# A change to a kernel

A Trainium2 kernel in Tile. Each change is traced through the code before it is run; then its result is given, and at the end why.

## The inputs

From the reference program:

~~~python
D_MODEL = 1024
BATCH = 1
SEQ = 512
DEPTH = 2
RWKV_WIDTH = D_MODEL // 2
RWKV_HEAD_DIM = 64
RWKV_HEADS = RWKV_WIDTH // RWKV_HEAD_DIM
W_LORA = 64
A_LORA = 64
G_LORA = 128
RWKV_PROJ = 3 * RWKV_WIDTH + W_LORA + A_LORA + G_LORA
RWKV_NORM_EPS = 64e-5
POOL_WINDOWS = (2, 4, 8, 16)
POOL_GROUPS = len(POOL_WINDOWS)
POOL_WIDTH = D_MODEL // 2
POOL_GROUP_DIM = POOL_WIDTH // POOL_GROUPS
EVEN_PROJ = RWKV_PROJ + POOL_WIDTH
CONV_CHANNELS = D_MODEL // 2
CONV_WIDTH = 31
RET_WIDTH = D_MODEL // 2
RET_HEAD_DIM = 64
RET_HEADS = RET_WIDTH // RET_HEAD_DIM
RET_CHUNK = 128
ROPE_BASE = 10000.0
ODD_PROJ = 2 * CONV_CHANNELS + 4 * RET_WIDTH
MIX_WIDTH = D_MODEL
MOE_GROUPS = 4
EXPERTS_PER_GROUP = 8
N_EXPERTS = MOE_GROUPS * EXPERTS_PER_GROUP
TOP_K_IN_GROUP = 2
D_EXPERT = 128
ALPHA = (2.0 * DEPTH) ** 0.25
BETA = (8.0 * DEPTH) ** -0.25
LN_EPS = 1e-5
kernel_name = "hybrid_rwkv7_pool_conformer_retention_hmoe"
_first_inputs = setup_inputs
~~~

The reference program's inputs, by name, type and shape:

~~~text
x: float32 [1, 512, 1024]
ev_w_in: float32 [1, 1024, 2304]
ev_mu: float32 [1, 1792]
ev_w0: float32 [1, 512]
ev_w2: float32 [1, 64, 512]
ev_a0: float32 [1, 512]
ev_a2: float32 [1, 64, 512]
ev_g2: float32 [1, 128, 512]
ev_k_k: float32 [1, 512]
ev_k_a: float32 [1, 512]
ev_r_k: float32 [1, 8, 64]
ev_lnx_g: float32 [1, 512]
ev_lnx_b: float32 [1, 512]
ev_pool_w: float32 [1, 4, 128, 128]
ev_pool_scale: float32 [1, 512]
ev_w_out: float32 [1, 1024, 1024]
od_w_in: float32 [1, 1024, 3072]
od_conv_w: float32 [1, 31, 512]
od_conv_b: float32 [1, 512]
od_cln_g: float32 [1, 512]
od_cln_b: float32 [1, 512]
od_gn_g: float32 [1, 512]
od_gn_b: float32 [1, 512]
od_w_out: float32 [1, 1024, 1024]
ln_mix_g: float32 [2, 1024]
ln_mix_b: float32 [2, 1024]
rg_w: float32 [2, 1024, 4]
rg_b: float32 [2, 4]
re_w: float32 [2, 1024, 32]
re_b: float32 [2, 32]
e_w1: float32 [2, 32, 1024, 128]
e_w3: float32 [2, 32, 1024, 128]
e_w2: float32 [2, 32, 128, 1024]
ln_ffn_g: float32 [2, 1024]
ln_ffn_b: float32 [2, 1024]
~~~

## The kernel

This version passes the check below. Parts that the changes do not touch are left out, as marked.

~~~python
import math
from contextlib import ExitStack
import concourse.bass as bass
import concourse.tile as tile
from concourse import mybir
from concourse.masks import make_identity
from concourse._compat import with_exitstack
F32 = mybir.dt.float32
F32R = mybir.dt.float32r
BF16 = mybir.dt.bfloat16
I32 = mybir.dt.int32
AF = mybir.ActivationFunctionType
OP = mybir.AluOpType
AX = mybir.AxisListType
PSUM = bass.MemoryType.PSUM
DRAM = bass.MemoryType.DRAM
D = 1024
S = 512
NT = S // 128
KT = D // 128
ALPHA = 4.0 ** 0.25
LN_EPS = 1e-5
# ... lines 23 to 25 left out
class Flow:
# ... lines 27 to 32 left out
        self.done = set()
        self.columns, self.warm = {}, {0: False}
        self.pe, self.V, self.A, self.G, self.D = (
            Flow.Engine(self, n, e) for n, e in (("PE", nc.tensor), ("V", nc.vector), ("A", nc.scalar), ("G", nc.gpsimd),
                                                 ("D", nc.sync)))
# ... lines 38 to 69 left out
    def note(self, e, op, args, kw, r):
# ... lines 71 to 79 left out
        if k not in self.made:
            n, ring = self.enter(out.tensor)
            bufs = out.tensor.bufs or out.tensor.tag_meta.bufs
# ... lines 83 to 90 left out
        ready = t1 + (2.0 if d == "D" else 0.0)
# ... lines 92 to 97 left out
    def enter(self, tensor):
        ring = self.rings.setdefault(tensor.tag, [])
        if tensor.name not in self.place:
            self.place[tensor.name] = len(ring)
            ring.append(tensor.name)
        return self.place[tensor.name], ring
# ... lines 104 to 118 left out
    def at(self, v, e):
        t, s = self.made.get(v.tensor.name, (0.0, "D"))
# ... lines 121 to 123 left out
    def wait(self, *keys):
        while not set(keys) <= self.done:
            yield None
    def take(self, pool, shape, name, bufs):
        taken = self.rooms.setdefault(name, [])
        while len(taken) >= bufs and not taken[-bufs]:
            yield None
        t = pool.tile(shape, F32, name=name)
        self.enter(t.tensor)
        taken.append(False)
        self.version += 1
        return t, (taken, len(taken) - 1)
    def give(self, room):
        room[0][room[1]] = True
        self.version += 1
    def run(self, streams):
        state = [[g, None] for g in streams]
        for st in state:
            st[1] = next(st[0])
        while state:
            best, moved = None, False
            k, part = divmod(self.free["PE"], self.TICK)
            short = self.columns.get(k, 0.0) < self.enough * self.lead * part / self.TICK
            for st in sorted(state, key=lambda st: not (short and st[0].__name__ == "dense")):
                while st[1] is None:
                    n = len(self.done), self.version
                    try:
                        st[1] = next(st[0])
                    except StopIteration:
                        state.remove(st)
                        moved = True
                        break
                    if st[1] is None and n == (len(self.done), self.version):
                        break
                    moved = True
                if st[1] is None:
                    continue
                e, needs = st[1]
                t = max([self.free[e]] + [self.at(v, e) for v in needs])
                if best is None or t < best[0] - self.slack:
                    best = t, st
            if best is None:
                if not moved:
                    raise RuntimeError("every stream is blocked")
                continue
            st = best[1]
            self.cur = st[0].__name__
            try:
                st[1] = next(st[0])
            except StopIteration:
                state.remove(st)
def run_streams(main, fill, ratio):
    t, credit = 0.0, 0.0
    ready = {id(g): 0.0 for g in main + fill}
    main, fill = list(main), list(fill)
    def step(group, force):
        nonlocal t
        for g in list(group):
            while ready[id(g)] <= t or force:
# ... lines 183 to 190 left out
                ready[id(g)] = t + r[1]
                return r[0]
        return None
    while main or fill:
        order = ((main, 1), (fill, 0)) if credit <= 0 else ((fill, 0), (main, 1))
        for group, m in order:
# ... lines 197 to 200 left out
        else:
            later = [ready[id(g)] for g in main + fill if ready[id(g)] > t]
# ... lines 203 to 208 left out
class Kernel:
    def __init__(self, ctx, tc, a, out, dbg=None):
        self.ctx, self.tc, self.nc, self.a, self.out, self.dbg = ctx, tc, tc.nc, a, out, dbg or {}
# ... lines 212 to 217 left out
    def setup(self):
        nc, a = self.nc, self.a
        cp = self.ctx.enter_context(self.tc.tile_pool(name="cp", bufs=1))
        self.cp = cp
        self.ident = cp.tile([128, 128], F32, name="ident")
        make_identity(nc, self.ident)
        self.x = cp.tile([128, NT, D], F32, name="x")
        self.nhalf = cp.tile([128, 1], F32, name="nhalf")
        nc.vector.memset(self.nhalf, -0.5)
        self.ones = cp.tile([128, 1], F32, name="ones")
        nc.vector.memset(self.ones, 1.0)
# ... lines 229 to 234 stand in the diff
        return t
    def x_room(self):
        t = [self.xp.tile([128, 4, S], F32R, name=f"x{n}") for n in range(4)]
        return t[:2], t[2:]
    def split(self, hi, lo, src, eng=None):
        nc = self.nc
        nc.scalar.copy(hi, src)
        (eng or nc.vector).tensor_tensor(lo, src, hi.bitcast(F32), op=OP.subtract)
    def mixer0(self):
        nc, tc, a = self.nc, self.tc, self.a
        flow = self.flow = Flow(nc)
        V, G, A, PE = flow.V, flow.G, flow.A, flow.pe
        mm = PE.matmul
        H2 = (0, 64)
        ctx = ExitStack()
        with ctx:
            enter = ctx.enter_context
            sp = enter(tc.tile_pool(name="m0", bufs=1))
            wp = enter(tc.tile_pool(name="w0", bufs=2))
            rp = enter(tc.tile_pool(name="r0", bufs=1))
            dp = enter(tc.tile_pool(name="d0", bufs=2))
            zp = enter(tc.tile_pool(name="z0", bufs=1))
            pp = enter(tc.tile_pool(name="pp", bufs=2, space=PSUM))
            pm = enter(tc.tile_pool(name="pm", bufs=2, space=PSUM))
            pi = enter(tc.tile_pool(name="pi", bufs=2, space=PSUM))
            py = enter(tc.tile_pool(name="py", bufs=1, space=PSUM))
            if MANUAL:
                enter(tc.manual_schedule())
# ... lines 263 to 266 left out
            order = [12, 4, 0, 13, 8, 5, 1, 9, 14, 6, 2, 10, 15, 7, 3, 11, 16, 17]
            items = [(W, 0, KT, 128 * ti, 128) for ti in order]
            items += [(Wo, k, 2, 512 * h, 512) for k in (4, 6, 0) for h in range(2)] + [(Wo, k, 1, 0, D) for k in (2, 3)]
# ... lines 270 to 289 left out
            flow.made[self.x.tensor.name] = 2.5, "D"
            fetch(0)
            mu = self.cols(sp, a["ev_mu"][0], 14, "mu")
            w0 = self.cols(sp, a["ev_w0"][0], 4, "w0")
            a0 = self.cols(sp, a["ev_a0"][0], 4, "a0")
            kk = self.cols(sp, a["ev_k_k"][0], 4, "kk")
# ... lines 296 to 300 left out
            lg = sp.tile([128, 4, 128], F32, name="lg")
# ... lines 302 to 331 left out
            V.tensor_scalar(omu, mu, -1.0, 1.0, op0=OP.mult, op1=OP.add)
# ... lines 333 to 335 left out
            V.tensor_scalar(nkk, kk, -1.0, None, op0=OP.mult)
# ... lines 337 to 339 left out
            done, wait = flow.done, flow.wait
            c8 = lambda t: t.rearrange("p (c t) -> p c t", t=64)
            bank = lambda pool, shape, name: flow.take(pool, [128] + shape, name, 2)
            def weights():
                for n in range(len(items)):
                    if n >= 2:
                        yield from wait(("wdone", n - 2))
                    halved[n] = yield from halve(raws.pop(n), V, "V")
                    done.add(("w", n))
                    fetch(n + 2)
            units = []
            def unit(parts):
                n = len(units)
                if n >= 2:
                    yield from wait(("read", n - 2))
                ps = None
                for k, (lhs, rhs) in enumerate(parts):
                    yield "PE", (lhs[0], lhs[1], rhs[0], rhs[1])
                    if ps is None:
                        ps = pp.tile([128, S], F32, name="pp")
                        units.append(ps)
                    for i, j in ((0, 0), (0, 1), (1, 0)):
                        mm(ps, lhs[i], rhs[j], start=k == 0 and i + j == 0, stop=k == len(parts) - 1 and i == 1)
                done.add(("unit", n))
            def dense():
                n = 0
                for n, ti in enumerate(order):
                    yield from wait(("w", n))
# ... lines 368 to 374 stand in the diff
                        n += 1
                        yield from wait(("w", n), *keys)
                        wt = halved.pop(n)
                        for t in range(NT):
                            ts = slice(128 * t, 128 * t + 128)
                            yield from unit([([q[:, k0 + k, ts] if m is pT else q[k][:, ts] for q in m],
                                              [w[:, k, :] for w in wt]) for k in range(2)])
                        done.add(("wdone", n))
                yield from wait(("w", n + 1), ("w", n + 2), ("o", 2), ("o", 3))
                wts = [halved.pop(n + 1 + k) for k in range(2)]
                for t in range(NT):
                    ts = slice(128 * t, 128 * t + 128)
                    for h in range(2):
                        yield from unit([([q[2 + k][:, ts] for q in yT], [w[:, 0, 512 * h:512 * h + 512] for w in wts[k]])
                                         for k in range(2)])
            def evacuate():
                n = 0
                for n, ti in enumerate(order):
                    yield from wait(("unit", n))
                    ps = units[n]
                    i = ti % 4
                    if ti >= 14:
                        if ti > 14:
                            yield from wait(("pooled", ti - 15))
                        yield "A", (ps,)
                        u = zp.tile([128, 16 + S], F32, name="pu")
                        G.memset(u[:, :16], 0.0)
                        A.copy(u[:, 16:], ps)
                        z[ti] = u
                    else:
                        if ti < 12 and i:
                            yield from wait(("v", i - 1) if ti // 4 == 2 else ("prep", i - 1))
                        yield "A", (ps,)
                        t = (zp if ti < 12 else sp).tile([128, S], F32, name=("zr", "zk", "zv", f"z{ti}")[ti // 4])
                        A.activation(t, ps, AF.Identity, scale=omu[:, ti:ti + 1])
                        yield "V", (t,)
                        V.scalar_tensor_tensor(t[:, 1:], ps[:, :S - 1], mu[:, ti:ti + 1], t[:, 1:], op0=OP.mult, op1=OP.add)
                        if ti == 12:
                            yield "A", (t,)
                            A.activation(t[:64], t[:64], AF.Tanh)
                        if ti == 13:
                            yield "A", (t,)
                            A.activation(t, t, AF.Sigmoid)
                        z[ti] = t
                    done.add(("z", ti))
                    done.add(("read", n))
                for scale in (ALPHA, 1.0, 1.0, 1.0):
                    for q in range(2 * NT):
                        n += 1
                        yield from wait(("unit", n))
                        t, h = (q % NT, q // NT) if n < len(order) + 6 * NT else (q // 2, q % 2)
                        yield "V", (units[n],)
# ... lines 427 to 432 stand in the diff
                f(ps)
                yield e, (ps,)
                return ps, room
            def small(lhsT, rhs):
                return product((lhsT, rhs), [S], lambda ps: mm(ps, lhsT, rhs, start=True, stop=True), "A")
            def head_sums(src):
                def f(ps):
                    for c in range(4):
                        mm(ps[:, c], src[:, 128 * c:128 * c + 128], hsel, start=True, stop=True)
                return product((src,), [4, 2], f, "V")
            def prep():
                for i in range(4):
                    ci = slice(128 * i, 128 * i + 128)
                    yield from wait(("z", 12))
                    if i:
                        yield from wait(("side", i - 1), ("G", i - 1))
                    if i >= 2:
                        yield from wait(("in", i - 2), ("o", i - 2))
                    ps, room = yield from small(wa2[:64, ci], z[12][:64])
                    sg = zp.tile([128, S], F32, name="sg")
                    A.activation(sg, ps, AF.Sigmoid, bias=w0[:, i:i + 1])
                    flow.give(room)
# ... lines 455 to 459 left out
                    A.activation(av, ps, AF.Sigmoid, bias=a0[:, i:i + 1])
                    flow.give(room)
# ... lines 462 to 464 left out
                    A.activation(pe[:, :, 1:], c8(cum), AF.Exp, scale=-EM05)
                    yield "A", (cum,)
                    pn = zp.tile([128, S], F32, name="pn")
                    A.activation(pn, cum, AF.Exp, scale=EM05)
                    pcol = dp.tile([128, 8], F32, name="pcol")
# ... lines 470 to 475 left out
                    yield from wait(("z", 4 + i))
# ... lines 477 to 485 left out
                    yield from wait(("z", i))
# ... lines 487 to 510 left out
                    yield from wait(("z", 13))
# ... lines 512 to 535 left out
            def solve():
                for i in range(4):
                    yield from wait(("ab", i))
                    if i >= 2:
                        yield from wait(("y", i - 2))
                    d = pre[i]
                    ar, b8, n2 = d["ar"], c8(d["bt"]), d["n2"]
                    by = d["by"] = dp.tile([128, 2, 4, 2, 64], F32, name="by")
                    lt, T, Tt = [], [], []
# ... lines 545 to 561 left out
                    for g in range(2):
                        yield "V", (lt[g],)
                        Tt.append(rp.tile([128, 4, 64], F32, name=f"Tt{g}"))
                        T.append(rp.tile([128, 4, 64], F32, name=f"T{g}"))
# ... lines 566 to 592 left out
                    yield from wait(("side", i))
# ... lines 594 to 636 left out
            def side():
                for i in range(4):
                    yield from wait(("ab", i))
                    if i >= 2:
                        yield from wait(("y", i - 2), ("o", i - 2))
                    if i:
                        yield from wait(("in", i - 1))
                    d = pre[i]
                    ar, n2 = d["ar"], d["n2"]
                    def turned(src, e):
                        def f(ps):
                            for c in range(4):
                                PE.transpose(ps[:, c], src(c), self.ident)
# ... lines 650 to 657 left out
                    yield from wait(("G", i))
# ... lines 659 to 662 left out
                    yield from wait(("z", 8 + i))
# ... lines 664 to 668 left out
                    yield from wait(("prep", i))
# ... lines 670 to 683 left out
                    def f(ps):
                        for h in range(2):
                            within(ps[:, h], lambda c: lk[:, h, c], lambda c: vt[:, c, h])
# ... lines 687 to 697 left out
            def states():
                for i in range(4):
                    yield from wait(("in", i))
                    if i:
                        yield from wait(("norm", i - 1))
                    d = pre[i]
                    M, R, N, by, yv, vt, wu, pcol = (d[n] for n in ("M", "R", "N", "by", "yv", "vt", "wu", "pcol"))
                    psy = d["psy"] = py.tile([128, 2, 512], F32, name="py")
                    ph = [psy[:, h, :256].rearrange("p (c v) -> p c v", v=64) for h in range(2)]
                    Sa = rp.tile([128, 8, 64], F32, name="Sa")
                    yield "PE", (yv, vt)
                    for h in range(2):
                        for c in range(4):
                            for p in H2:
                                mm(ph[h][p:p + 64, c], yv[p:p + 64, h, c], vt[p:p + 64, c, h], start=not c, stop=False,
                                   skip_group_check=True)
                    for h in range(2):
                        yield "PE", (by, wu[h])
                        for c in range(4):
                            for p in H2:
                                mm(ph[h][p:p + 64, c], by[p:p + 64, h, c, 1], wu[h][p:p + 64, c, 1], start=False, stop=False,
                                   skip_group_check=True)
                    St = N[:, 0, 0]
                    for c in range(1, 8):
                        if c < 7:
                            ps, room = yield from bank(pm, [64], "pm")
                            yield "PE", (St,)
                            for h in H2:
                                mm(ps[h:h + 64], M[h:h + 64, c // 2, c % 2], St[h:h + 64], start=True, stop=True)
                            Sn = Sa[:, c + 1]
                            V.scalar_tensor_tensor(Sn, ps, pcol[:, c:c + 1], N[:, c // 2, c % 2], op0=OP.mult, op1=OP.add)
                            flow.give(room)
                        d["S", c] = St
                        St = Sn
                    for c in (1, 0, 2, 3):
                        yield "PE", (Sa,)
                        for s in range(2):
                            for h in range(2):
                                p = h ^ s
                                if c + p:
                                    i0, o0 = H2[h], H2[p]
                                    mm(ph[h][o0:o0 + 64, c], R[i0:i0 + 64, c, p], d["S", 2 * c + p][i0:i0 + 64], start=False,
                                       stop=c == 3, skip_group_check=True)
                    d["ph"] = psy[:, :, :256].rearrange("p h (c v) -> p h c v", v=64)
                    done.add(("y", i))
            def heads():
                for i in range(4):
                    yield from wait(("y", i), ("gv", i))
                    d = pre.pop(i)
                    ph, bv, gv = (d[n] for n in ("ph", "bv", "gv"))
                    st = rp.tile([128, 2, 4, 6], F32, name="bst")
                    mv = rp.tile([128, 2, 4, 2], F32, name="bmv")
# ... lines 750 to 757 left out
                    rs = rp.tile([128, 2, 4], F32, name="rs")
# ... lines 759 to 771 left out
                    def f(ps):
                        for c in range(4):
                            PE.transpose(ps[:, c], yf[:, c], self.ident)
# ... lines 775 to 777 left out
                    flow.give(room)
                    if i == 2:
                        yield from wait("x^T")
                        room = self.xp.tile([128, 2, 2, S], F32R, name="x0")
# ... lines 782 to 784 left out
                    A.copy(yT[0][i], yg)
                    e = "V" if i == 3 else "G"
                    yield e, (yT[0][i],)
                    (V if i == 3 else G).tensor_tensor(yT[1][i], yg, yT[0][i].bitcast(F32), op=OP.subtract)
                    done.add(("o", i))
            def pools():
                for g in range(4):
                    yield from wait(("z", 14 + g))
                    u = s = z[14 + g]
                    for b in range(g + 1):
                        yield "G", (s,)
                        s2 = zp.tile([128, 16 + S], F32, name=f"ps{b % 2}")
                        m = 1 << b
                        G.memset(s2[:, :16], 0.0)
                        G.tensor_tensor(s2[:, 16:], s[:, 16:], s[:, 16 - m:16 + S - m], op=OP.add)
                        s = s2
                    yield "V", (s,)
                    pl = zp.tile([128, S], F32, name="pl", tag=f"ps{(g + 1) % 2}")
                    V.scalar_tensor_tensor(pl, s[:, 16:], 1.0 / (2 << g), u[:, 16:], op0=OP.mult, op1=OP.subtract)
                    fx = zp.tile([128, 16], F32, name="fx")
                    V.tensor_tensor(fx, s[:, 16:32], invc[:, g, :], op=OP.mult)
                    V.tensor_tensor(pl[:, :16], fx, u[:, 16:32], op=OP.subtract)
                    ps, room = yield from small(pw[:, g, :], pl)
                    yp = zp.tile([128, S], F32, name="yp", tag="pu")
                    A.activation(yp, ps, AF.Copy, scale=psc[:, g:g + 1])
                    flow.give(room)
                    yield "A", (yp,)
                    A.copy(pT[0][:, g, :], yp)
                    yield "G", (pT[0],)
# ... lines 814 to 820 stand in the diff
        mm = nc.tensor.matmul
        ctx = ExitStack()
        with ctx:
            enter = ctx.enter_context
            wp = enter(tc.tile_pool(name="w1", bufs=2))
            bp = enter(tc.tile_pool(name="b1", bufs=2))
            sp = enter(tc.tile_pool(name="m1", bufs=1))
            pp = enter(tc.tile_pool(name="pp1", bufs=2, space=PSUM))
            ptp = enter(tc.tile_pool(name="pt1", bufs=2, space=PSUM))
            psc = enter(tc.tile_pool(name="ps1", bufs=2, space=PSUM))
            pre = enter(tc.tile_pool(name="pr1", bufs=1, space=PSUM))
            W, Wo = a["od_w_in"][0], a["od_w_out"][0]
            items = [(W, 0, KT, ((512 + 128 * i, 128), (128 * i, 128))) for i in range(4)]
            items += [(W, 0, KT, ((1024 + 256 * i, 256),)) for i in range(8)]
            items += [(Wo, r, 4, ((c, 512),)) for r in (0, 4) for c in (0, 512)]
            raws, halved = {}, {}
            def fetch(n):
                if n < len(items):
                    w, r, nk, cols = items[n]
                    raws[n] = wp.tile([128, nk, sum(m for _, m in cols)], F32, name="wr")
                    at = 0
                    for c, m in cols:
                        nc.sync.dma_start(raws[n][:, :, at:at + m],
                                          w[128 * r:128 * (r + nk), c:c + m].rearrange("(k p) c -> p k c", p=128))
                        at += m
            def split(n, eng=None):
                if n in raws:
                    raw = raws.pop(n)
                    hi = wp.tile(list(raw.shape), F32R, name="wh")
                    lo = wp.tile(list(raw.shape), F32R, name="wl")
                    self.split(hi, lo, raw, eng or G)
                    halved[n] = hi, lo
            def take(n):
                split(n, V)
                fetch(n + 2)
                return halved.pop(n)
# ... lines 857 to 873 left out
            ps = ptp.tile([128, 4, 31], F32, name="pt")
# ... lines 875 to 881 left out
                    ps = ptp.tile([128, 4, 128], F32, name="pt")
# ... lines 883 to 891 left out
            us, taps, done = {}, [], set()
            def wait(*keys):
                while not set(keys) <= done:
                    yield "blocked"
# ... lines 896 to 921 left out
            def projections():
# ... lines 923 to 969 left out
                for h in range(2):
                    wt = take(12 + h)
                    for t in range(NT):
                        if t == 1:
                            split(13 + h)
                        yield from wait(("mc", t))
                        yield from out_part(wt, [m[:, :, 128 * t:128 * t + 128] for m in mc], t, h, ALPHA)
                done.add("conv out")
            def out_part(wt, m, t, h, scale):
# ... lines 979 to 984 left out
                xs = x[:, t, 512 * h:512 * h + 512]
                V.scalar_tensor_tensor(xs, xs, scale, ps, op0=OP.mult, op1=OP.add)
            def conv_norm():
                yield from wait("conv", "x^T")
                mc.extend(self.xp.tile([128, 4, S], F32R, name=f"x{j}") for j in range(2))
                for t in range(NT):
                    ts = slice(128 * t, 128 * t + 128)
                    ps = ptp.tile([128, 512], F32, name="pt")
                    for i in range(4):
                        nc.tensor.transpose(ps[:, 128 * i:128 * i + 128], acc[:, i, ts], self.ident)
                    st = bp.tile([128, 6], F32, name="cst")
                    V.bn_stats(st, ps)
                    mv = bp.tile([128, 2], F32, name="cmv")
                    V.bn_aggr(mv, st)
                    rs = bp.tile([128, 1], F32, name="crs")
# ... lines 1000 to 1004 left out
                    ps = ptp.tile([128, 4, 128], F32, name="pt")
# ... lines 1006 to 1014 left out
            def retention():
                R = None
                dmh = dm.rearrange("p (i g) t -> p g i t", g=2)
                for n in range(NT):
                    yield from wait(("qkv", n))
                    if n > 1:
                        yield from wait(("norm", n - 2))
# ... lines 1022 to 1024 left out
                    ps = ptp.tile([128, 4, 128], F32, name="pt")
# ... lines 1026 to 1030 left out
                    ps = ptp.tile([128, 4, 128], F32, name="pt")
# ... lines 1032 to 1040 left out
                    pss = [psc.tile([128, 4, 128], F32, name="ps") for g in range(2)]
# ... lines 1042 to 1074 left out
                    st = bp.tile([128, 8, 6], F32, name="rst")
                    mv = bp.tile([128, 8, 2], F32, name="rmv")
# ... lines 1077 to 1080 left out
                    rs = bp.tile([128, 8], F32, name="rrs")
# ... lines 1082 to 1085 left out
                    for g in range(2):
                        V.tensor_tensor(r8[:, g::2], prs[g], mv[:, g::2, 0].unsqueeze(2).to_broadcast([128, 4, 64]),
                                        op=OP.subtract)
                    V.tensor_tensor(r8, r8, rs.unsqueeze(2).to_broadcast([128, 8, 64]), op=OP.mult)
                    done.add(("ret", n))
                    yield 0.9, 2.0
            def ret_norm():
                for n in range(NT):
                    yield from wait(("ret", n), "gr")
                    yield 0, 3.5
                    ts = slice(128 * n, 128 * n + 128)
                    ps = ptp.tile([128, 4, 128], F32, name="pt")
                    for i in range(4):
                        nc.tensor.transpose(ps[:, i], rn[n][:, 128 * i:128 * i + 128], self.ident)
                    done.add(("norm", n))
                    yr = bp.tile([128, 4, 128], F32, name="yc")
                    for i in range(4):
                        A.activation(yr[:, i], ps[:, i], AF.Identity, scale=gng[:, i:i + 1], bias=gnb[:, i:i + 1])
                    V.tensor_tensor(yr, yr, sgr[:, :, ts], op=OP.mult)
                    mr[n] = [bp.tile([128, 4, 128], F32R, name=f"mr{j}") for j in range(2)]
                    self.split(*mr[n], yr)
                    yield 0.85, 2.5
                    done.add(("mr", n))
            def ret_out():
                yield from wait("conv out")
                wt = [take(14), take(15)]
                for t in range(NT):
                    yield from wait(("mr", t))
                    for h in range(2):
                        yield from out_part(wt[h], mr[t], t, h, 1.0)
            run_streams([ret_norm(), conv_norm(), retention()], [projections(), ret_out()], 1.0)
    def moments(self, pool, x):
        nc = self.nc
        st = pool.tile([128, 2, 6], F32, name="lst")
        for h in range(2):
            nc.vector.bn_stats(st[:, h, :], x[:, 512 * h:512 * h + 512])
        mv = pool.tile([128, 2], F32, name="lmv")
        nc.vector.bn_aggr(mv, st.rearrange("p a b -> p (a b)"))
        rs = pool.tile([128, 1], F32, name="lrs")
# ... lines 1125 to 1137 stand in the diff
        mm = nc.tensor.matmul
        ctx = ExitStack()
        with ctx:
            enter = ctx.enter_context
# ... lines 1142 to 1218 stand in the diff
                xg.append(t_)
            def small(name, *shape, dt=F32):
                return sp.tile([128] + list(shape), dt, name=name)
            gl = lg[:, :, 0:4]
            el = lg[:, :, 4:36].rearrange("p t (g e) -> p t g e", g=4)
            def first_max(src, n, ir, tag):
                m = small("fm_m" + tag, NT)
                V.tensor_reduce(m, src, axis=AX.X, op=OP.max)
                v = small("fm_v" + tag, NT, n)
                V.tensor_tensor(v, src, m.unsqueeze(2).to_broadcast([128, NT, n]), op=OP.is_equal)
                V.tensor_tensor(v, v, ir.unsqueeze(1).to_broadcast([128, NT, n]), op=OP.mult)
# ... lines 1230 to 1232 left out
                V.tensor_tensor(oh, v, vm.unsqueeze(2).to_broadcast([128, NT, n]), op=OP.is_equal)
# ... lines 1234 to 1236 left out
            V.tensor_tensor(es, el, Go.unsqueeze(3).to_broadcast([128, NT, 4, 8]), op=OP.mult)
# ... lines 1238 to 1245 left out
            def spread(dst, o):
                V.tensor_tensor(dst.rearrange("p t (g e) -> p t g e", g=4), o.unsqueeze(2).to_broadcast([128, NT, 4, 8]),
                                Go.unsqueeze(3).to_broadcast([128, NT, 4, 8]), op=OP.mult)
# ... lines 1249 to 1251 left out
            for t in range(NT):
                for u in range(t):
                    mm(pp[:, t], trb[:, 128:], M[:, u], start=u == 0, stop=False)
                mm(pp[:, t], trb[:, :128], M[:, t], start=t == 0, stop=True)
# ... lines 1256 to 1299 left out
            def fetch(p, idx):
                G.indirect_dma_start(
                    out=xg[p % NG], out_offset=None, in_=xd,
                    in_offset=bass.IndirectOffsetOnAxis(ap=idx, axis=0),
# ... lines 1304 to 1307 left out
            V.tensor_tensor(ge, gl, gm.unsqueeze(2).to_broadcast([128, NT, 4]), op=OP.subtract)
# ... lines 1309 to 1311 left out
            V.tensor_tensor(m2, m2, m1, op=OP.subtract)
# ... lines 1313 to 1316 left out
            V.reciprocal(gates[:, 0], gates[:, 0])
            V.tensor_tensor(gates[:, 1], gates[:, 0], e21, op=OP.mult)
            gb = small("gb", 2, NT, dt=BF16)
            for w in range(2, 5):
                V.tensor_copy(gb, gates)
                V.tensor_copy(dig[:, :, :, w], gb)
                if w < 4:
                    V.tensor_tensor(gates, gates, gb, op=OP.subtract)
            for c in range(2):
                digits(c, 2, 5, E, ev)
            tg = py.tile([128, 3, 16], F32, name="ptg", tag="py")
# ... lines 1328 to 1333 stand in the diff
                    ps = pt.tile([128, 4, 128], F32, name="pt")
                    for k in range(4):
                        kk = 4 * g + k
                        nc.tensor.transpose(ps[:, k], xrows[:, 128 * kk:128 * kk + 128], self.ident)
                    for k in range(4):
                        kk = 4 * g + k
                        A.activation(xt[:, kk], ps[:, k], AF.Identity, scale=gc[:, kk:kk + 1], bias=bc[:, kk:kk + 1])
                return xt
            def hidden(xt, ws, gate):
                hp = ph.tile([128, 2, 128], F32, name="ph")
                for k in range(KT):
                    for j in range(2):
                        mm(hp[64 * j:64 * j + 64], xt[:, k, 64 * j:64 * j + 64], ws[j][0][:, k],
                           start=k == 0, stop=k == KT - 1)
                hs = bp.tile([128, 128], F32, name="hs")
# ... lines 1349 to 1351 left out
            def down(hs):
                ps = pt.tile([128, 128], F32, name="pth", tag="pt")
                nc.tensor.transpose(ps, hs, self.ident)
                hT = bp.tile([128, 128], F32, name="hT")
                A.copy(hT, ps)
                return hT
            def outputs(hT, ws):
                yh = bp.tile([128, D], F32R, name="yh", bufs=4)
                yl = bp.tile([128, D], F32R, name="yl", bufs=4)
                for half in range(2):
                    ps = py.tile([128, 512], F32, name="py")
                    h = slice(512 * half, 512 * half + 512)
                    for j in range(2):
                        mm(ps[64 * j:64 * j + 64], hT[:, 64 * j:64 * j + 64], ws[j][1][:, h], start=True, stop=True)
                    self.split(yh[:, h], yl[:, h], ps)
                return yh, yl
            def places(tok):
                P = bp.tile([128, S], F32R, name="P", bufs=4)
                V.tensor_scalar(P, it, tok, None, op0=OP.is_equal)
                return P
            def combine(parts, t, half, scale):
# ... lines 1373 to 1377 left out
                xs = x[:, t, 512 * half:512 * half + 512]
                V.scalar_tensor_tensor(xs, xs, scale, ps, op0=OP.mult, op1=OP.add)
            def overflow():
# ... lines 1381 to 1397 left out
                pi = small("pi", 2, NT, dt=I32)
# ... lines 1399 to 1438 left out
            xt = columns(xg[0])
            for p in range(16):
                ws, wq = wq[:2], wq[2:]
# ... lines 1442 to 1464 left out
                xt = nxt
            wq = [load_expert(block_expert(n)) for n in range(2)]
# ... lines 1467 to 1580 left out
~~~

## The check

Each version is built for the chip and then run in the instruction-level simulator with its race detector on. The run must end, and the outputs must be finite and agree with the reference within bounds. A version can fail by a data race, a semaphore race, a deadlock, NaN or inf, wrong values, a read of memory that it has not written, or a refusal by the build. The simulator fills memory that was never written with NaN and refuses most reads of bytes that still belong to an earlier tile. Tile gives a tile its slot at its first write; tiles of one tag take their slots in the order in which the code first writes them, while other ready work may be reordered; a deadlock over slots is found when the kernel is built.

## Change 1, to the kernel above

~~~diff
--- before.py
+++ after.py
@@ -229,6 +229,7 @@
         self.idc = cp.tile([128, 64], F32, name="idc")
         nc.sync.dma_start(self.idc, a["c_id64"])
         self.xp = self.ctx.enter_context(self.tc.tile_pool(name="xp", bufs=1))
+        self.dp = self.ctx.enter_context(self.tc.tile_pool(name="dp", bufs=1, space=DRAM))
     def cols(self, pool, ap, n, name):
         t = pool.tile([128, n], F32, name=name)
         self.nc.sync.dma_start(t, ap.rearrange("(n p) -> p n", p=128))
@@ -368,7 +369,7 @@
                     wt = halved.pop(n)
                     yield from unit([([w[:, k, :] for w in wt], [x[k // 4][:, k % 4, :] for x in xT]) for k in range(KT)])
                     done.add(("wdone", n))
-                done.add("x^T")
+                done.update(("x^T", "room"))
                 for m, k0 in ((pT, 0), (pT, 2), (yT, 0)):
                     keys = [("p" if m is pT else "o", k0 + k) for k in range(2)]
                     for h in range(2):
@@ -427,6 +428,8 @@
                         xs = self.x[:, t, 512 * h:512 * h + 512]
                         V.scalar_tensor_tensor(xs, xs, scale, units[n], op0=OP.mult, op1=OP.add)
                         done.add(("read", n))
+                        if n >= len(order) + 6 * NT and h:
+                            done.add(("x", t))
             def product(needs, shape, f, e):
                 ps, room = yield from bank(pm, shape, "pm")
                 yield "PE", needs
@@ -814,7 +817,13 @@
                     G.tensor_tensor(pT[1][:, g, :], yp, pT[0][:, g, :].bitcast(F32), op=OP.subtract)
                     done.add(("pooled", g))
                     done.add(("p", g))
-            flow.run([states(), heads(), solve(), evacuate(), side(), prep(), weights(), dense(), pools()])
+            def room(pool, name):
+                def take(shape):
+                    t, r = yield from bank(pool, shape, name)
+                    return t, lambda: flow.give(r)
+                return take
+            begin = self.start(0, flow, rp, room(pi, "pi"), room(pm, "pm"))
+            flow.run([states(), heads(), solve(), evacuate(), *begin, side(), prep(), weights(), dense(), pools()])
     def mixer1(self):
         nc, tc, a, x = self.nc, self.tc, self.a, self.x
         V, G, A = nc.vector, nc.gpsimd, nc.scalar
@@ -1125,13 +1134,119 @@
         nc.vector.tensor_scalar(rs, mv[:, 1:2], LN_EPS, None, op0=OP.add)
         nc.gpsimd.tensor_tensor(rs, rs, self.nhalf, op=OP.pow)
         return mv[:, 0:1], rs
-    def normalise(self, pool, x):
-        mu, rs = self.moments(pool, x)
-        self.nc.vector.tensor_scalar(x, x, mu, rs, op0=OP.subtract, op1=OP.mult)
     def layer_norm(self, pool, x, g, b):
         mu, rs = self.moments(pool, x)
         self.nc.vector.scalar_tensor_tensor(x, x, mu, g, op0=OP.subtract, op1=OP.mult)
         self.nc.vector.scalar_tensor_tensor(x, x, rs, b, op0=OP.mult, op1=OP.add)
+    def load_expert(self, L, e, tiles, dma):
+        w13, w2 = tiles
+        if isinstance(e, int):
+            w1_, w3_, w2_ = (self.a[n][L, e] for n in ("e_w1", "e_w3", "e_w2"))
+        else:
+            w1_, w3_, w2_ = (self.a[n][L, bass.ds(e, 1)].rearrange("o p f -> (o p) f") for n in ("e_w1", "e_w3", "e_w2"))
+        dma(w13[:, :, 0, :], w1_.rearrange("(k p) f -> p k f", p=128))
+        dma(w13[:, :, 1, :], w3_.rearrange("(k p) f -> p k f", p=128))
+        dma(w2, w2_)
+        return tiles
+    def start(self, L, flow, pool, turn, sums):
+        a, x = self.a, self.x
+        V, G, A, PE, D_ = flow.V, flow.G, flow.A, flow.pe, flow.D
+        mm = PE.matmul
+        st = self.begun = {}
+        done, wait = flow.done, flow.wait
+        def ready():
+            yield from wait("room")
+            st["xt"] = self.xp.tile([128, 2, KT, 128], F32, name="x1")
+            w13 = self.xp.tile([128, KT, 2, 128], F32, name="x2")
+            rest = self.xp.tile([128, 2 * D], F32, name="x3")
+            at = D
+            def part(n):
+                nonlocal at
+                at += n
+                return rest[:, at - n:at]
+            rw = st["rw"] = part(KT * 36).rearrange("p (k e) -> p k e", e=36)
+            rb = part(36)
+            st["gc"], st["bc"] = gc, bc = part(KT), part(KT)
+            st["ri"] = part(116)
+            st["tri"] = part(256)
+            st["dv"] = part(2 * NT).rearrange("p (t w) -> p t w", w=2)
+            st["lg"] = part(NT * 36).rearrange("p (t e) -> p t e", e=36)
+            st["rc"] = rc = part(2 * 36).rearrange("p (j e) -> p j e", e=36)
+            dma = D_.dma_start
+            dma(rw[:, :, 0:4], a["rg_w"][L].rearrange("(k p) e -> p k e", p=128))
+            dma(rw[:, :, 4:36], a["re_w"][L].rearrange("(k p) e -> p k e", p=128))
+            dma(rb[:, 0:4], a["rg_b"][L].unsqueeze(0).to_broadcast([128, 4]))
+            dma(rb[:, 4:36], a["re_b"][L].unsqueeze(0).to_broadcast([128, 32]))
+            for t_, n in ((gc, "ln_mix_g"), (bc, "ln_mix_b")):
+                dma(t_, a[n][L].rearrange("(k p) -> p k", p=128))
+            dma(st["ri"], a["c_iota"])
+            dma(st["tri"], a["c_tri"])
+            dma(st["dv"], a["c_dv"])
+            st["first"] = self.load_expert(L, 0, (w13, rest[:, :D]), dma)
+            ps, give = yield from sums([2, 36])
+            yield "PE", (rw, bc)
+            for k in range(KT):
+                mm(ps[:, 0], bc[:, k:k + 1].to_broadcast([128, 128]), rw[:, k, :], start=k == 0, stop=k == KT - 1)
+            yield "G", (rw,)
+            G.tensor_tensor(rw, rw, gc.unsqueeze(2).to_broadcast([128, KT, 36]), op=OP.mult)
+            yield "PE", (rw,)
+            for k in range(KT):
+                mm(ps[:, 1], self.ones.to_broadcast([128, 128]), rw[:, k, :], start=k == 0, stop=k == KT - 1)
+            yield "V", (ps,)
+            V.tensor_tensor(rc[:, 0], ps[:, 0], rb, op=OP.add)
+            V.tensor_scalar(rc[:, 1], ps[:, 1], -1.0, None, op0=OP.mult)
+            give()
+            done.add("router")
+        def norms(t):
+            yield from wait(("x", t))
+            xs = x[:, t, :]
+            ms = pool.tile([128, 2, 6], F32, name=f"lst{t}")
+            for h in range(2):
+                yield "V", (xs,)
+                V.bn_stats(ms[:, h, :], xs[:, 512 * h:512 * h + 512])
+            mv = pool.tile([128, 2], F32, name=f"lmv{t}")
+            V.bn_aggr(mv, ms.rearrange("p a b -> p (a b)"))
+            rs = pool.tile([128, 1], F32, name=f"lrs{t}")
+            V.tensor_scalar(rs, mv[:, 1:2], LN_EPS, None, op0=OP.add)
+            yield "G", (rs,)
+            G.tensor_tensor(rs, rs, self.nhalf, op=OP.pow)
+            st["mv", t], st["rs", t] = mv, rs
+            done.add(("mv", t))
+            yield "V", (rs,)
+            nm = pool.tile([128, 1], F32, name=f"lnm{t}")
+            V.scalar_tensor_tensor(nm, mv[:, 0:1], -1.0, rs, op0=OP.mult, op1=OP.mult)
+            yield from wait(("turned", t))
+            yield "A", (nm,)
+            A.activation(xs, xs, AF.Identity, scale=rs, bias=nm)
+            A.dma_start(self.xd[128 * t:128 * t + 128, :], xs)
+        def logits(t):
+            yield from wait(("x", t), "router")
+            if t >= 2:
+                yield from wait(("lg", t - 2))
+            xt, rw, rc, lg = (st[n] for n in ("xt", "rw", "rc", "lg"))
+            for g in range(2):
+                ps, give = yield from turn([4, 128])
+                yield "PE", (x,)
+                for k in range(4):
+                    kk = 4 * g + k
+                    PE.transpose(ps[:, k], x[:, t, 128 * kk:128 * kk + 128], self.ident)
+                yield "A", (ps,)
+                A.copy(xt[:, t % 2, 4 * g:4 * g + 4], ps)
+                give()
+            done.add(("turned", t))
+            ps, give = yield from sums([36])
+            yield "PE", (xt,)
+            for k in range(KT):
+                mm(ps, xt[:, t % 2, k], rw[:, k, :], start=k == 0, stop=k == KT - 1)
+            yield from wait(("mv", t))
+            yield "V", (ps,)
+            V.scalar_tensor_tensor(lg[:, t], rc[:, 1], st["mv", t][:, 0:1], ps, op0=OP.mult, op1=OP.add)
+            give()
+            yield "V", (lg, st["rs", t])
+            V.scalar_tensor_tensor(lg[:, t], lg[:, t], st["rs", t], rc[:, 0], op0=OP.mult, op1=OP.add)
+            done.add(("lg", t))
+        self.xd = self.dp.tile([S, D], F32, name=f"xd{L}")
+        return [ready()] + [f(t) for t in range(NT) for f in (logits, norms)]
     def moe(self, L, last):
         nc, tc, a, x = self.nc, self.tc, self.a, self.x
         V, G, A = nc.vector, nc.gpsimd, nc.scalar
@@ -1142,77 +1257,42 @@
             sp = enter(tc.tile_pool(name="e", bufs=1))
             bp = enter(tc.tile_pool(name="eb", bufs=2))
             wp = enter(tc.tile_pool(name="ew", bufs=6))
-            dp = enter(tc.tile_pool(name="ed", bufs=1, space=DRAM))
             py = enter(tc.tile_pool(name="pyy", bufs=2, space=PSUM))
             pr = enter(tc.tile_pool(name="pr", bufs=2, space=PSUM))
             pt = enter(tc.tile_pool(name="pt", bufs=2, space=PSUM))
             ph = enter(tc.tile_pool(name="ph", bufs=2, space=PSUM))
-            xd = dp.tile([S, D], F32, name="xd")
-            room = [self.xp.tile([128, 2 * D], F32, name=f"x{n}") for n in range(4)]
-            rows = [room[1 - i // 2][:, D * (i % 2):D * (i % 2) + D] for i in range(4)]
-            at = D
-            def part(n):
-                nonlocal at
-                at += n
-                return room[3][:, at - n:at]
-            rw = part(KT * 36).rearrange("p (k e) -> p k e", e=36)
-            nc.sync.dma_start(rw[:, :, 0:4], a["rg_w"][L].rearrange("(k p) e -> p k e", p=128))
-            nc.sync.dma_start(rw[:, :, 4:36], a["re_w"][L].rearrange("(k p) e -> p k e", p=128))
-            rb = part(36)
-            nc.sync.dma_start(rb[:, 0:4], a["rg_b"][L].unsqueeze(0).to_broadcast([128, 4]))
-            nc.sync.dma_start(rb[:, 4:36], a["re_b"][L].unsqueeze(0).to_broadcast([128, 32]))
-            gc, bc = part(KT), part(KT)
-            for t_, n in ((gc, "ln_mix_g"), (bc, "ln_mix_b")):
-                nc.sync.dma_start(t_, a[n][L].rearrange("(k p) -> p k", p=128))
-            ri = part(116)
-            nc.sync.dma_start(ri, a["c_iota"])
+            xd = self.xd if L == 0 else None
+            def load_expert(e):
+                tiles = wp.tile([128, KT, 2, 128], F32, name="w13"), wp.tile([128, D], F32, name="w2")
+                return self.load_expert(L, e, tiles, nc.sync.dma_start)
+            if L:
+                with tc.manual_schedule():
+                    flow = Flow(nc)
+                    flow.done |= {"room"} | {("x", t) for t in range(NT)}
+                    def bank(pool, name):
+                        def take(shape):
+                            t, room = yield from flow.take(pool, [128] + shape, name, 2)
+                            return t, lambda: flow.give(room)
+                        return take
+                    flow.run(self.start(L, flow, bp, bank(pt, "pt"), bank(ph, "ph")))
+                xd = self.xd
+            st = self.begun
+            gc, bc, lg, dv, ri, tri = (st[n] for n in ("gc", "bc", "lg", "dv", "ri", "tri"))
             ir4, ir8, i64, i16 = ri[:, 0:4], ri[:, 28:36], ri[:, 36:100], ri[:, 100:116]
-            tri = part(256)
-            nc.sync.dma_start(tri, a["c_tri"])
-            dv = part(2 * NT).rearrange("p (t w) -> p t w", w=2)
-            nc.sync.dma_start(dv, a["c_dv"])
-            def load_expert(e, tiles=None):
-                w13, w2 = tiles or (wp.tile([128, KT, 2, 128], F32, name="w13"), wp.tile([128, D], F32, name="w2"))
-                if isinstance(e, int):
-                    w1_, w3_, w2_ = (a[n][L, e] for n in ("e_w1", "e_w3", "e_w2"))
-                else:
-                    w1_, w3_, w2_ = (a[n][L, bass.ds(e, 1)].rearrange("o p f -> (o p) f") for n in ("e_w1", "e_w3", "e_w2"))
-                nc.sync.dma_start(w13[:, :, 0, :], w1_.rearrange("(k p) f -> p k f", p=128))
-                nc.sync.dma_start(w13[:, :, 1, :], w3_.rearrange("(k p) f -> p k f", p=128))
-                nc.sync.dma_start(w2, w2_)
-                return w13, w2
-            wq = [load_expert(0, (room[2].rearrange("p (k j f) -> p k j f", k=KT, j=2), room[3][:, :D]))]
+            wq = [st["first"]]
+            room = [self.xp.tile([128, 2 * D], F32, name=f"x{n}") for n in (1, 0)]
+            rows = [room[i // 2][:, D * (i % 2):D * (i % 2) + D] for i in range(4)]
+            it = sp.tile([128, S], F32, name="it")
+            nc.sync.dma_start(it, a["c_tokens"])
+            wq += [load_expert(e) for e in range(1, 7)]
             for i, n in enumerate(("ln_mix_g", "ln_mix_b", "ln_ffn_g", "ln_ffn_b")):
                 nc.sync.dma_start(rows[i], a[n][L].unsqueeze(0).to_broadcast([128, D]))
-            it = sp.tile([128, S], F32, name="it")
-            nc.sync.dma_start(it, a["c_tokens"])
+            manual = ExitStack()
+            manual.enter_context(tc.manual_schedule())
             trb = sp.tile([128, 256], BF16, name="trb")
             G.tensor_copy(trb, tri)
-            wq += [load_expert(e) for e in range(1, 7)]
-            ps = ph.tile([128, 36], F32, name="ph")
-            for k in range(KT):
-                mm(ps, bc[:, k:k + 1].to_broadcast([128, 128]), rw[:, k, :], start=k == 0, stop=k == KT - 1)
-            rbb = sp.tile([128, 36], F32, name="rbb")
-            V.tensor_tensor(rbb, ps, rb, op=OP.add)
-            rwg = sp.tile([128, KT, 36], F32, name="rwg")
-            G.tensor_tensor(rwg, rw, gc.unsqueeze(2).to_broadcast([128, KT, 36]), op=OP.mult)
             NG = 4
             xg = []
-            lg = sp.tile([128, NT, 36], F32, name="lg")
-            for t in range(NT):
-                self.normalise(bp, x[:, t, :])
-                nc.scalar.dma_start(xd[128 * t:128 * t + 128, :], x[:, t, :])
-                xt = bp.tile([128, KT, 128], F32, name="xt")
-                for g in range(2):
-                    ps = pt.tile([128, 4, 128], F32, name="pt")
-                    for k in range(4):
-                        kk = 4 * g + k
-                        nc.tensor.transpose(ps[:, k, :], x[:, t, 128 * kk:128 * kk + 128], self.ident)
-                    A.copy(xt[:, 4 * g:4 * g + 4, :], ps)
-                ps = ph.tile([128, 36], F32, name="ph")
-                for k in range(KT):
-                    mm(ps, xt[:, k, :], rwg[:, k, :], start=k == 0, stop=k == KT - 1)
-                V.tensor_tensor(lg[:, t, :], ps, rbb, op=OP.add)
             for i in range(NG):
                 t_ = sp.tile([128, D], F32, name=f"xg{i}")
                 G.memset(t_, 0.0)
@@ -1328,6 +1408,7 @@
             table(tg, poh, ev, 2, 5)
             gs = small("gs", 16)
             V.tensor_reduce(gs, tg.rearrange("p w e -> p e w"), axis=AX.X, op=OP.add)
+            manual.close()
             def columns(xrows):
                 xt = bp.tile([128, KT, 128], F32, name="xt")
                 for g in range(2):
~~~

### Trace

1. The hunks, in order.
- `setup`: new DRAM pool `self.dp` (name "dp", bufs=1), held by the kernel's own context.
- `dense`: `done.update(("x^T", "room"))` replaces one key.
- `evacuate`: adds `("x", t)` when `n >= len(order) + 6 * NT and h`.
- End of `mixer0`: wrapper `room(pool, name)`, then `self.start(0, flow, rp, room(pi, "pi"), room(pm, "pm"))`, whose generators join `flow.run`.
- `normalise` goes. `load_expert` becomes a method. `start` is new, with `ready`, `norms(t)` and `logits(t)`, using tags x1, x2, x3, `lst{t}`, `lmv{t}`, `lrs{t}`, `lnm{t}`, `xd{L}` and PSUM tags pi/pm (L=0) or pt/ph (L=1).
- `moe`: the setup, router and normalise loop go. For L=1 `start` runs under `tc.manual_schedule()`. Rows go to x1 and x0. A second manual region runs from `trb` to `manual.close()`.

2. Do x1, x2 and x3 become free when `ready` takes them? The first `dense` loop reads `x[k // 4][:, k % 4, :]` for `x in xT`, which is x0 to x3 in two halves. "room" is added after that loop has issued every such matmul. `heads` takes only x0, after the same point. x0 and x1..x3 therefore go to different owners, and Tile orders the new DMAs after the PE reads. The sync queue may wait there, but those PE instructions are already issued ahead and need no later fetch. Closed by `yield from wait("room")`.

3. Sizes. An old x tile is 4*512 = 2048 floats. `xt` is 2*8*128 = 2048, w13 is 8*2*128 = 2048, and `rest` is 2048. The parts start at 1024: 288+36+8+8+116+256+8+144+72 = 936, so they end at 1960, inside 2048. `rest[:, :D]` for w2 is disjoint from them. The new small tiles in `rp` are 48+8+4+4 bytes per t, under 1 KiB in all after rounding; the total of `mixer0` cannot be formed.

4. Is `("x", t)` set only when a row block is final? `len(order)` is 18 and n leaves the first loop at 17. The four passes use n = 18..25, 26..33, 34..41 and 42..49. The threshold is 18+24 = 42. In the last pass t, h = q//2, q%2, which matches `dense`, whose last loop is t outer, h inner. n=43 gives ("x", 0), n=45 gives ("x", 1), n=49 gives ("x", 3). Both halves have been accumulated by then, the h=0 half one unit earlier. Closed by `if n >= len(order) + 6 * NT and h`.

5. Router arithmetic. The old value is ((x-mu)*rs)·(rw*g) + (b·rw + rb). The new one is `rc[:, 1]*mu + ps`, with rc1 = -sum(rw*g), then times rs plus rc0. These are the same expression. rc0 needs the raw `rw`: its eight matmuls are issued before the in-place G multiply, and Tile orders that write after the reads. The second sum is issued after the multiply. `self.ones` holds 1.0 from setup. The reordering of fp32 sums is small.

6. PSUM groups in `ps` [2, 36]: `ps[:, 0]` finishes all eight matmuls before `ps[:, 1]` starts. The Trainium skill's PSUM page says `first_mm` clears bits and not data, so the first sum survives the second `start=True`. V reads both after the last matmul. Each scalar_tensor_tensor has at most one PSUM tensor. Closed by the group order.

7. Operand legality. G touches `rw`, `rs`, `nhalf`, all in SBUF. PE writes only PSUM. `A.activation(xs, xs, ... scale=rs, bias=nm)` takes two [128, 1] pointers. nm = -mu*rs, so the result is (x-mu)*rs as before. The in-place write follows the transposes through `wait(("turned", t))`, and Tile also sees the PE and V reads of `xs`. `A.dma_start` follows the activation through Tile's dependency. Whether `Flow.note` prices a DMA on A is in left-out lines.

8. Can the streams block each other? `norms(t)` adds ("mv", t) before it waits for ("turned", t). `logits(t)` adds ("turned", t) before it waits for ("mv", t). There is no cycle. `logits(2)` waits for ("lg", 0), which frees `xt[:, 0]`; `logits(3)` waits for ("lg", 1). `ready` gives its bank before "router", so both banks of the sum tag are usable by logits.

9. Slot order on the turn tag, first trips for L=1. After "router", logits(0) takes bank A and logits(1) takes B. Both want PE, and the earlier stream wins a tie, so A is written first, then B. After A is copied and given, logits(0) takes C (`taken[-2]` is A). After B is given, logits(1) takes D (`taken[-2]` is B). First writes follow the takes in this trace. For L=0, ("x", t) arrives one t at a time, and ("x", 3) needs ("o", 3), so solving and heads have released their banks. Could a take precede a write out of order? On a tie the state order keeps it.

10. L=1 starts with a new `Flow`. `{"room"}` and every ("x", t) are preset. `ready` runs to its first PE yield, so `st` is filled before any logits stream passes "router". `begun` is replaced there, and `xd = self.xd` is read again after `start`, so the gather uses xd1. For L=0 it uses xd0 from `mixer0`. Both are whole-row writes for t = 0..3, ordered before the gather through the DRAM tile.

11. x tags in `moe`. `room` is taken for (1, 0): rows 0 and 1 on x1, rows 2 and 3 on x0, as `room[1 - i // 2]` gave before. The x1 DMA waits for the last logits matmul reading `xt`, and x0 waits for the last yT matmul or, in layer 1, for `mc`. Both readers are issued earlier and wait for none of these DMAs. The x2 and x3 tiles stay alive through `st["first"]`, gc, bc, lg. `wp` gets six `w13` and six `w2` tiles for experts 1..6, in six slots per tag.

12. The manual region. Code order is a legal serial order: `trb` reads `tri`, the xg memsets come before `fetch`, and the `small` tiles have own names. In-order issue adds no backward wait on the printed lines. Between the regions sit only sync DMAs with earlier sources. The removed names `rwg`, `rbb`, `normalise`, `dp` appear in no printed line afterwards; left-out lines cannot be checked.

13. Weighing. No fault follows from the printed lines. The riskiest new access is the early reuse of x1..x3 inside `mixer0`, closed by "room" following the last xT matmul. Next is the in-place normalise of x beside the transposes, closed by ("turned", t) and Tile's tracking. The remaining risk is in unseen lines: SBUF left in `mixer0`, DMA handling in `Flow`, and manual regions placed between automatic ones. The forecast is that the version passes.

Verdict before the run: it passes the check (chance of passing: 73 in 100).

### Result

The version passed the check.

## Why change 1 passed

A near version deadlocked:

~~~text
DeadlockException: Deadlock detected!
Tile x1_3852 (needed by I-3886, InstDMACopy from kernel.py::1289) is waiting for a slot of tag 'x1' (without tag= or offset=, a tile's tag is its name) of pool 'xp' (bufs=1); all of that tag's slots are held by x1_2758.
Tile lrs_3713 (needed by I-3714, InstTensorScalarPtr from kernel.py::44) is waiting for a slot of tag 'lrs' (without tag= or offset=, a tile's tag is its name) of pool 'r0' (bufs=1); all of that tag's slots are held by lrs_3660.
If the tiles on a line above must be live at the same time, raise bufs= for their tag or give some of them another tag.
  line 1658, in kernel: with _tile.TileContext(nc) as tc:
~~~

From that version to this one:

~~~diff
--- before.py
+++ after.py
@@ -1201,11 +1201,11 @@
             yield from wait(("x", t))
             xs = x[:, t, :]
-            ms = pool.tile([128, 2, 6], F32, name="lst")
+            ms = pool.tile([128, 2, 6], F32, name=f"lst{t}")
             for h in range(2):
                 yield "V", (xs,)
                 V.bn_stats(ms[:, h, :], xs[:, 512 * h:512 * h + 512])
-            mv = pool.tile([128, 2], F32, name="lmv")
+            mv = pool.tile([128, 2], F32, name=f"lmv{t}")
             V.bn_aggr(mv, ms.rearrange("p a b -> p (a b)"))
-            rs = pool.tile([128, 1], F32, name="lrs")
+            rs = pool.tile([128, 1], F32, name=f"lrs{t}")
             V.tensor_scalar(rs, mv[:, 1:2], LN_EPS, None, op0=OP.add)
             yield "G", (rs,)
@@ -1214,5 +1214,5 @@
             done.add(("mv", t))
             yield "V", (rs,)
-            nm = pool.tile([128, 1], F32, name="lnm")
+            nm = pool.tile([128, 1], F32, name=f"lnm{t}")
             V.scalar_tensor_tensor(nm, mv[:, 0:1], -1.0, rs, op0=OP.mult, op1=OP.mult)
             yield from wait(("turned", t))
~~~

The easiest place to break was the set of small tiles in `norms(t)`. Four `norms` streams run interleaved in `flow.run`, and each keeps `mv` and `rs` past its own body: `st["mv", t], st["rs", t] = mv, rs`. `logits(t)` reads both later, and the stream's own `A.activation(xs, xs, ... scale=rs, bias=nm)` reads `rs` after `yield from wait(("turned", t))`. For L=0 the pool is `rp`, "r0", bufs=1.

With one name, the next stream's `V.tensor_scalar(rs, ...)` needs the slot of an `rs` whose readers may be issued later. The near version's message shows this: `lrs_3713` waits on tag 'lrs' of pool 'r0', held by `lrs_3660`. The message does not name the reader still missing, and the value of `MANUAL` is not printed; in manual order a reader of the holder that is issued behind the waiting write on the same engine cannot run, so neither moves. The line about `x1_3852` is likely a consequence: rows cannot take x1 while `logits` work that reads the old x1 tile is stuck.

`name=f"lrs{t}"` and its three companions give each t its own tag, so the slot wait vanishes. The rule comes from the message (a tile's tag is its name, bufs slots per tag) and from the settled order of first writes.

On a chip. No chip run of this version is shown, and a pass in the simulator leaves that open.

The trace in hindsight. The forecast was right, but the step that mattered is thin. Step 3 counts the small tiles of `norms(t)` only as bytes; step 8 checks the keys between `norms` and `logits`, not the slots of these small tiles, and concludes "There is no cycle". That holds for the keys, and the per-t names make it hold for slots too, a reason never given. Step 13 ranks the early reuse of x1 to x3 in `mixer0` as riskiest; the near version's message does name x1, but for the rows' later take of it in `moe`, and the repair changed only the names in `norms(t)`.

Recounted: parts sum to 936 and end at 1960; n=43, 45, 49 give t=0, 1, 3; 64 bytes raw for each t. Steps 7, 12 and 13 left doubts on unseen lines; the pass settles the build, space and order as checked.

To carry over. When a generator over tiles is run as several interleaved streams under manual order, check every tile it keeps past a wait: with bufs=1 and one name, a later stream's first write can precede the reads that free the slot.
